# A change to a kernel

A Trainium2 kernel in raw Bass. Each change is traced through the code before it is run; then its result is given, and at the end why.

## The inputs

From the reference program:

~~~python
D_MODEL = 1024
BATCH = 1
SEQ = 512
DEPTH = 1
DEC_BATCH = 1
DEC_SEQ = 256
PAST_LEN = 128
GRID_W = 64
EPS = 1e-6
POOL_WIDTH = D_MODEL // 2
POOL_WINDOWS = (2, 4, 8, 16)
POOL_GROUPS = len(POOL_WINDOWS)
POOL_GROUP_DIM = POOL_WIDTH // POOL_GROUPS
HEAD_DIM = 64
N_Q_HEADS = 8
N_KV_HEADS = 2
GQA_GROUP = N_Q_HEADS // N_KV_HEADS
ATTN_WIDTH = N_Q_HEADS * HEAD_DIM
KV_WIDTH = N_KV_HEADS * HEAD_DIM
MIX_WIDTH = POOL_WIDTH + ATTN_WIDTH
IN_WIDTH = POOL_WIDTH + ATTN_WIDTH + 2 * KV_WIDTH
ROPE_HALF = HEAD_DIM // 2
ROPE_THETA = 10000.0
ATTN_SCALE = 1.0 / math.sqrt(HEAD_DIM)
Q_BLOCK = 128
PEER_HEADS = 8
PEER_NKEYS = 128
PEER_EXPERTS = PEER_NKEYS * PEER_NKEYS
PEER_KEY_DIM = 256
PEER_HALF = PEER_KEY_DIM // 2
PEER_TOPK = 16
PEER_CHUNK = 128
kernel_name = "hymba_pool_gqa_peer_encoder"
_drawn_inputs = setup_inputs
def setup_inputs(seed: int = 0) -> dict:
    key = jax.random.key(seed)
    ks = jax.random.split(key, 15)
    f32 = jnp.float32
    nrm = lambda k, shape, s: jax.random.normal(k, shape, f32) * s
    return {
        "x_prompt": nrm(ks[0], (BATCH, SEQ, D_MODEL), 1.0),
        "x_sample": nrm(ks[1], (DEC_BATCH, DEC_SEQ, D_MODEL), 1.0),
        "norm1_g": 1.0 + nrm(ks[2], (DEPTH, D_MODEL), 0.02),
        "w_in": nrm(ks[3], (DEPTH, D_MODEL, IN_WIDTH), D_MODEL ** -0.5),
        "pool_w": nrm(ks[4], (DEPTH, POOL_GROUPS, POOL_GROUP_DIM, POOL_GROUP_DIM), POOL_GROUP_DIM ** -0.5),
        "pool_scale": 1.0 + nrm(ks[5], (DEPTH, POOL_WIDTH), 0.02),
        "q_norm_g": 1.0 + nrm(ks[6], (DEPTH, HEAD_DIM), 0.02),
        "k_norm_g": 1.0 + nrm(ks[7], (DEPTH, HEAD_DIM), 0.02),
        "w_out": nrm(ks[8], (DEPTH, MIX_WIDTH, D_MODEL), MIX_WIDTH ** -0.5),
        "norm2_g": 1.0 + nrm(ks[9], (DEPTH, D_MODEL), 0.02),
        "peer_wq": nrm(ks[10], (DEPTH, D_MODEL, PEER_HEADS * PEER_KEY_DIM), D_MODEL ** -0.5),
        "peer_subkeys": nrm(ks[11], (DEPTH, PEER_HEADS, 2, PEER_NKEYS, PEER_HALF), PEER_HALF ** -0.5),
        "peer_u": nrm(ks[12], (DEPTH, PEER_EXPERTS, D_MODEL), D_MODEL ** -0.5),
        "peer_v": nrm(ks[13], (DEPTH, PEER_EXPERTS, D_MODEL), PEER_HEADS ** -0.5),
    }
def setup_inputs(seed=0):
    import zlib
    import numpy as np
    out = dict(_drawn_inputs(seed))
    spreads = {}
    factors = {'norm1_g': 2.779, 'pool_scale': 8.216, 'q_norm_g': 8.0, 'k_norm_g': 8.0, 'norm2_g': 21.362}
    for name, (base, spread) in spreads.items():
        noise = np.random.default_rng([zlib.crc32(name.encode()), seed]).standard_normal(out[name].shape)
        drawn = base * np.exp(spread * noise) if base else spread * noise
        out[name] = __import__('jax').numpy.asarray(drawn.astype(out[name].dtype))
    for name, factor in factors.items():
        out[name] = (out[name] * factor).astype(out[name].dtype)
    return out
~~~

## The kernel

This version passes the check below. Parts that the changes do not touch are left out, as marked.

~~~python
import numpy as np
from contextlib import ExitStack
import concourse.bass as bass
from concourse import mybir
P = 128
D = 1024
KD = D // P
SEQ_TILES = ((0, 4), (4, 2))
TT = 6
TOK = TT * P
HALF = TOK // 2
WC = 256
N_WIN, N_WOUT, HEADS = 5, 4, 8
N_W = N_WIN + N_WOUT + HEADS
QK = 640
K_COL, V_COL, POOL_COL = 512, 640, 768
ZW = 1280
NK = 128
TOPK = 16
EPS = 1e-6
LOWEST = -3.4028234663852886e38
GRID_W, ROPE_HALF, ROPE_THETA = 64, 32, 10000.0
WINDOWS = (2, 4, 8, 16)
DT = 4
NDEN, NSPA = DT * P, (TT - DT) * P
BLK = 32
NBLK = NDEN // BLK
SG = 4
NG_DEN = NDEN // SG
CH = 8
RING = 6
DOTS = 2 * NK
SBUF0 = 16512
ITEMS = 2 * DOTS
def group_slab(g):
    return 7 + g * 108 // NG_DEN
def topk_slab(q):
    return q * 90 // NK
def dots_by(e):
    return 4 * min(e + 1, 90) // 3 + 13 * max(e - 89, 0) // 4
def items_by(e):
    return min(ITEMS, dots_by(NK - 1) + (ITEMS - dots_by(NK - 1)) * (e + 1) // 125)
GELU_LATE = min(e for e in range(NK) if items_by(e) >= DOTS) + 2
class Steps:
    def __init__(self, eng, sem):
        self.eng, self.sem, self.n = eng, sem, 0
    def did(self, instruction):
        instruction.then_inc(self.sem, 1)
        self.n += 1
        return self.n
    def settle(self):
        self.eng.wait_ge(self.sem, self.n)
    def step(self, instruction):
        self.did(instruction)
        self.settle()
    def rewind(self):
        self.settle()
        self.eng.sem_inc(self.sem, -self.n)
        self.n = 0
def build(nc, io):
    F32, F32R, U32 = mybir.dt.float32, mybir.dt.float32r, mybir.dt.uint32
    ALU, ACT, AX = mybir.AluOpType, mybir.ActivationFunctionType, mybir.AxisListType
    ds = bass.ds
    ctx = ExitStack()
    with ctx:
        def sb(name, words, dt=F32):
            return ctx.enter_context(nc.sbuf_tensor(name, [P, words], dt))
        def sem(name):
            return ctx.enter_context(nc.semaphore(name))
        def at(name, word, words, dt=F32):
            return nc.alloc_sbuf_tensor_at(name, [P, words], dt, offset=SBUF0 + 4 * word)
        FTh_ = at("feat_hi", 0, 6144, F32R)
        FTl_ = at("feat_lo", 6144, 6144, F32R)
        Wr_ = at("w_raw", 12288, 4096)
        Wh_ = at("w_hi", 16384, 4096, F32R)
        Wl_ = at("w_lo", 20480, 4096, F32R)
        A_ = at("arena_a", 24576, 17664)
        B_ = at("arena_b", 42240, 5760)
        KV_ = at("keys_values", 48000, 3840, F32R)
        vecs = at("vecs", 51840, 20)
        ident = at("ident", 51864, P)
        iota = at("iota", 51992, P)
        poolw = at("poolw", 52120, 4 * P)
        st = at("stats", 52632, 384)
        iu = at("index_u32", 53016, 96, U32)
        SP_ = at("sparse", 48000, 3840)
        eidx_ = at("expert_ids", 48000 + 2816, 256, U32)
        ring_a, ring_b, ring_c = at("ring_a", 4096, 2048), at("ring_b", 6144 + 4096, 2048), at("ring_c", 16384, 2048)
        ua_hi, ua_lo = at("ua_hi", 24576 + 13312, 1024, F32R), at("ua_lo", 24576 + 14336, 1024, F32R)
        vh_ = at("v_hi_slots", 24576 + 4096, 4096, F32R)
        vla_, vlb_ = at("v_lo_slots_a", 24576 + 8192, 2048, F32R), at("v_lo_slots_b", 24576 + 15360, 2048, F32R)
        Gb_ = at("gates_b", 0, 4096)
        yf_ = at("y_final", 6144, 4096)
        ps = ctx.enter_context(nc.psum_tensor("ps", [P, 8, 512], F32))
        def view(buf, at, *shape):
            n = int(np.prod(shape))
            v = buf[:, at:at + n]
            if len(shape) == 2:
                return v.rearrange("p (a b) -> p a b", a=shape[0])
            if len(shape) == 3:
                return v.rearrange("p (a b c) -> p a b c", a=shape[0], b=shape[1])
            if len(shape) == 4:
                return v.rearrange("p (a b c d) -> p a b c d", a=shape[0], b=shape[1], c=shape[2])
            return v
        FTh, FTl = view(FTh_, 0, KD, TOK), view(FTl_, 0, KD, TOK)
        Wr, Wh, Wl = (view(w, 0, 2, KD, WC) for w in (Wr_, Wh_, Wl_))
# ... lines 107 to 133 left out
        def yt(t):
            return y[:, t, :] if t < DT else SP_[:, (t - DT) * D:(t - DT + 1) * D]
        FDh, FDl = view(FTh_, 0, KD, NDEN), view(FTl_, 0, KD, NDEN)
        FSh, FSl = view(FTh_, KD * NDEN, KD, NSPA), view(FTl_, KD * NDEN, KD, NSPA)
# ... lines 138 to 151 left out
        oh_g = view(A_, 15360, 4, SG, P)
        Gst = view(A_, 0, 2, NK, BLK)
        s_in = view(A_, 9216, 2, 2, P)
        gel = view(B_, 0, 3, NDEN)
# ... lines 156 to 163 left out
        CV = view(B_, 2944, HEADS, TOPK)
        IDX = view(B_, 3072, 2, P)
        CE = view(B_, 3328, HEADS, TOPK)
# ... lines 167 to 173 left out
        vl = [b[:, D * i:D * i + D] for b in (vla_, vlb_) for i in range(2)]
        G2 = [view(b, a, NBLK, CH, BLK) for b, a in ((B_, 1536), (Gb_, 0))]
        gel2 = view(Wr_, 0, 4, NDEN)
        Aw = view(A_, 12288, 2, NDEN)
        Ah, Al = view(Wl_, 0, 2, NDEN), view(Wl_, 1024, 2, NDEN)
        yf = view(yf_, 0, DT, D)
# ... lines 180 to 202 left out
        u_in = [sem(f"u_in{i}") for i in range(3)]
        u_hi, u_lo, h_mm, gelu_ok = (sem(n) for n in ("u_hi", "u_lo", "h_mm", "gelu_ok"))
        gel_out = [sem(f"gel_out{i}") for i in range(3)]
        s_load = [sem(f"s_load{i}") for i in range(2)]
# ... lines 207 to 214 left out
        v_in = [sem(f"v_in{i}") for i in range(4)]
        gel_in = [sem(f"gel_in{i}") for i in range(4)]
        G_in = [sem(f"G_in{i}") for i in range(2)]
        a_mul, a_hi, a_lo, v_hi, v_lo, a_mm, acc_done, acc_ev, done = (
            sem(n) for n in ("a_mul", "a_hi", "a_lo", "v_hi", "v_lo", "a_mm", "acc_done", "acc_ev", "done"))
        dve_step, zero_v = sem("dve_step"), sem("zero_v")
        score_tiles = (4, 5, 0, 1, 2, 3)
# ... lines 222 to 227 left out
        def groups_in(e):
            return [g for g in range(NG_DEN) if group_slab(g) == e]
        def quarters_in(e):
            return [q for q in range(NK) if topk_slab(q) == e]
        x_tiles = [io["x_prompt"][0, P * t:P * t + P, :] for t in range(4)] + \
                  [io["x_sample"][0, P * t:P * t + P, :] for t in range(2)]
# ... lines 234 to 241 left out
        NG = len(units) // 2
        NU = len(units)
        def pe_split_product(out, lh, ll, rh, rl, first, last):
            nc.tensor.matmul(out, lh, rh, start=first, stop=False)
            nc.tensor.matmul(out, lh, rl, start=False, stop=False)
            return nc.tensor.matmul(out, ll, rh, start=False, stop=last)
        block = ctx.enter_context(nc.Block())
        @block.sync
        def _(sp):
            def load_xt(k):
                sp.dma_start(xst[:, k, :], io["xT"][:, k, :]).then_inc(xt_in[k], 16)
            def load_w(n, slot):
                sp.dma_start(Wr[:, slot, :, :], io["w_all"][ds(n, 1), :, :, :].squeeze(0)).then_inc(w_in[slot], 16)
# ... lines 255 to 281 left out
            def load_u(e):
                sp.dma_start(ur[e % 3], io["uT"][e]).then_inc(u_in[e % 3], 16)
            sp.wait_ge(y_ev, 6 + 24)
            load_u(0)
            def load_scores(i):
                t, h = topk_tiles[i // 8], i % 8
                sp.dma_start(s_in[:, i % 2, :, :], s_dram[h, :, spilled[t], :].rearrange("p (a b) -> p a b", a=2)
                             ).then_inc(s_load[i % 2], 16)
# ... lines 290 to 303 left out
            for e in range(3):
                sp.wait_ge(u_lo, e + 1)
                load_u(e + 3)
            def store_g(b, piece):
                c0 = 4 * piece
                sp.dma_start(g_dram[c0:c0 + 4, :, b, :].rearrange("c p x -> p c x"),
                             Gst[:, b % 2, CH * c0:CH * (c0 + 4), :].rearrange("p (c e) t -> p c (e t)", c=4)
                             ).then_inc(g_out[b % 2], 16)
            def load_v(e):
                sp.dma_start(vr[:, e % 4, :], io["v"][e]).then_inc(v_in[e % 4], 16)
            def load_gel(e):
                sp.dma_start(gel2[:, e % 4, :], gel_dram[e]).then_inc(gel_in[e % 4], 16)
            def load_gates(c, piece):
                b0 = 4 * piece
                sp.dma_start(G2[c % 2][:, b0:b0 + 4, :, :],
                             g_dram[c, :, b0:b0 + 4, :].rearrange("p b (e t) -> p b e t", e=CH)
                             ).then_inc(G_in[c % 2], 16)
            v_first = group_slab(8 * NBLK - 9) + 6
            for e in range(NK):
                for q in quarters_in(e - 1):
                    i = q // 4
                    if q % 4 == 0 and i + 2 < 32:
                        sp.wait_ge(s_read, i + 1)
                        load_scores(i + 2)
# ... lines 328 to 347 left out
                if e + 6 < NK:
                    sp.wait_ge(u_lo, e + 4)
                    load_u(e + 6)
            for x in range(3):
# ... lines 352 to 358 left out
            for x in range(2):
                sp.wait_ge(a_mul, x + 1)
                load_gel(x + 4)
            for e in range(NK):
                if e + 6 < NK:
                    sp.wait_ge(a_mul, e + 3)
                    load_gel(e + 6)
                if e + 7 < NK:
                    sp.wait_ge(v_lo, e + 4)
                    load_v(e + 7)
                if e >= CH and e % CH < 4 and e // CH + 1 < NK // CH:
                    load_gates(e // CH + 1, e % CH)
                if e == CH + 1:
                    for t in range(DT):
                        sp.dma_start(yf[:, t, :], y_dram[t]).then_inc(y_in, 16)
            for s in range(2):
                sp.wait_ge(item_ok, ITEMS - 1 + s)
                sp.dma_start(out_tiles[DT + s], yt(DT + s)).then_inc(done, 16)
            for t in range(DT):
# ... lines 378 to 381 left out
        def _(act):
            act.sem_inc(exp_ok, 3)
            act.sem_inc(z_ev, 6)
            def w_split_hi(n):
                act.wait_ge(w_in[n % 2], 16 * (n // 2 + 1))
                if 2 <= n < 2 + N_WIN:
                    act.wait_ge(z_mm, 6 * (n - 1))
                elif n >= 2:
                    act.wait_ge(y_mm, 6 * (n - 1 - N_WIN))
                nc.scalar.activation(Wh[:, n % 2, :, :], Wr[:, n % 2, :, :], ACT.Copy).then_inc(w_hi, 1)
# ... lines 392 to 406 left out
            def z_out(c):
                for t in range(TT):
                    if c == 3 and t == 1:
                        act.wait_ge(var10, 1)
                        nc.scalar.activation(rs10, tmp10, ACT.Sqrt).then_inc(root10, 1)
                    act.wait_ge(z_mm, 6 * c + t + 1)
                    nc.scalar.activation(z[:, t, c * WC:(c + 1) * WC], ps[:, t, 0:WC], ACT.Copy,
                                         scale=rs1[:, t:t + 1]).then_inc(z_ev, 1)
# ... lines 415 to 418 left out
            def pooled_out(gi):
                for q, (t0, n) in enumerate(SEQ_TILES):
                    act.wait_ge(pool_mm, 2 * gi + q + 1)
                    if gi >= 2:
                        act.wait_ge(mix_mm, 2 * (gi - 2) + q + 1)
                    nc.scalar.activation(pooled[:, gi % 2, t0 * P:(t0 + n) * P], ps[:, q, 0:n * P],
                                         ACT.Copy).then_inc(pool_ev, 1)
            def mix_out(gi):
                for q, (t0, n) in enumerate(SEQ_TILES):
                    act.wait_ge(mix_mm, 2 * gi + q + 1)
                    nc.scalar.activation(FTh[:, 4 + gi, t0 * P:(t0 + n) * P], ps[:, 2 + q, 0:n * P], ACT.Copy,
                                         scale=pool_scale[:, gi:gi + 1]).then_inc(mix_hi, 1)
# ... lines 431 to 437 left out
            def take_pair(j):
                nc.scalar.activation(qTh, qT_all[:, ds(j, 1), :].squeeze(1), ACT.Copy).then_inc(q_hi, 1)
# ... lines 440 to 449 left out
            def pt_out(j, u):
                n = SEQ_TILES[units[u][0]][1]
                if u % 2 == 0:
                    act.wait_ge(pv_mm, j * NG + (u // 2 + 1))
                act.wait_ge(p_tr, j * NU + (u + 5))
                nc.scalar.activation(PTh[:, u // 2 % 2, 0:n, (u % 2) * P:(u % 2 + 1) * P],
                                     ps[:, 3 + u % 3, 0:n * P].rearrange("p (a b) -> p a b", a=n),
                                     ACT.Copy).then_inc(pt_hi, 1)
            def o_out(j, q):
                t0, n = SEQ_TILES[q]
                act.wait_ge(pv_mm, j * NG + (2 * q + 6))
                nc.scalar.activation(FTh[:, ds(j, 1), t0 * P:(t0 + n) * P].squeeze(1), ps[:, 6 + q, 0:n * P],
                                     ACT.Copy).then_inc(o_hi, 1)
            def pair(j, first=False):
# ... lines 464 to 466 left out
                for u, (q, hh, t) in enumerate(units):
# ... lines 468 to 474 left out
                    elif not first:
                        pt_out(j - 1, NU + u - 3)
                    if u in (0, 5) and not first:
                        o_out(j - 1, u // 5)
            pair(0, True)
# ... lines 480 to 507 left out
            def q_out(h, n):
                act.wait_ge(qp_mm, 4 * h + n + 1)
                dst = qpT[:, h % 2, n % 2, :]
                nc.scalar.activation(dst[:, NDEN:TOK] if n < 2 else dst[:, 0:NDEN],
                                     ps[:, n, 0:NSPA if n < 2 else NDEN], ACT.Copy).then_inc(qp_ev, 1)
            def score_out(h, i):
                t, b = score_tiles[i], 4 + (6 * h + i) % 4
                act.wait_ge(s_mm, 6 * h + i + 1)
                if i == 1 and h >= 2:
                    act.wait_ge(s_out[h % 2], 16 * (h // 2))
                dst = s_sb[:, h % 2, spilled[t], :] if t in spilled else s_early[:, h, t // 4, :]
                nc.scalar.activation(dst, ps[:, b, 0:256], ACT.Copy).then_inc(s_ev, 1)
            def u_split_hi(e):
                act.wait_ge(u_in[e % 3], 16 * (e // 3 + 1))
                nc.scalar.activation(uh[e % 3], ur[e % 3], ACT.Copy).then_inc(u_hi, 1)
# ... lines 523 to 562 left out
            def gates_out(g):
                b = g // 8
                act.wait_ge(g_mm, g + 1)
                if g % 8 == 0 and b >= 2:
                    act.wait_ge(g_out[b % 2], 64 * (b // 2))
                nc.scalar.activation(Gst[:, b % 2, :, (g % 8) * SG:(g % 8 + 1) * SG], G_ps[g % 2],
                                     ACT.Copy).then_inc(g_ev, 1)
            def exp_of(t):
                act.wait_ge(ce_ok, softmax_tiles.index(t) + 1)
                e = gts[:, t - DT, :, :] if t >= DT else CE
                nc.scalar.activation(e, e, ACT.Exp).then_inc(ce_exp, 1)
            def v_split_hi(e):
                act.wait_ge(v_in[e % 4], 16 * (e // 4 + 1))
                nc.scalar.activation(vh[:, e % 4, :], vr[:, e % 4, :], ACT.Copy).then_inc(v_hi, 1)
            def a_split_hi(e):
                act.wait_ge(a_mul, e + 1)
                nc.scalar.activation(Ah[:, e % 2, :], Aw[:, e % 2, :], ACT.Copy).then_inc(a_hi, 1)
            for e in range(NK):
                act.wait_ge(h_mm, e + 1)
# ... lines 582 to 599 left out
            def gelu_hid(chunk):
                act.wait_ge(item_ok, DOTS if chunk else 192)
                h_ = hid[:, 1, 64:P] if chunk else SP_[:, 2560:2752]
                nc.scalar.activation(h_, h_, ACT.Gelu).then_inc(hid_gelu, 1)
            for e in range(NK):
                if e >= 1:
                    act.wait_ge(a_mm, e)
                if e + 1 < NK:
                    a_split_hi(e + 1)
                if e + 3 < NK:
                    v_split_hi(e + 3)
                if e == 2:
                    gelu_hid(0)
                if e == GELU_LATE:
                    gelu_hid(1)
        @block.gpsimd
        def _(pool):
            for v in (Vh, Vl):
                nc.gpsimd.memset(v.bitcast(F32), 0.0).then_inc(zero_v, 1)
            steps = Steps(pool, rope_step)
            for t in range(TT):
                pool.wait_ge(zn_ok, t + 1)
                src = zn[:, t % 2, :].rearrange("p (g a i) -> p g a i", a=2, i=16)
                dst = qkr[:, t, :].rearrange("p (g a i) -> p g a i", a=2, i=16)
                ta = rt[:, 0, :].rearrange("p (h g i) -> p h g i", g=2, i=16)
                tb = rt[:, 1, :].rearrange("p (h g i) -> p h g i", g=2, i=16)
                c = cos[:, t, :, :].unsqueeze(1).to_broadcast([P, 10, 2, 16])
                s = sin[:, t, :, :].unsqueeze(1).to_broadcast([P, 10, 2, 16])
                def part(v, a):
                    return v[:, :, a, :].rearrange("p (h g) i -> p h g i", g=2)
                for first, second, op, o in ((c, s, ALU.subtract, 0), (s, c, ALU.add, 1)):
                    steps.did(nc.gpsimd.tensor_tensor(ta, part(src, 0), first, ALU.mult))
                    steps.step(nc.gpsimd.tensor_tensor(tb, part(src, 1), second, ALU.mult))
                    ins = nc.gpsimd.tensor_tensor(part(dst, o), ta, tb, op)
                    if o == 0:
                        steps.step(ins)
                    else:
                        ins.then_inc(rope_ok, 1)
                        pool.wait_ge(rope_ok, t + 1)
            def scale(j):
                for u, (q, hh, t) in enumerate(units):
                    n = SEQ_TILES[q][1]
                    pool.wait_ge(sum_inv, j * NU + (u + 1))
                    nc.gpsimd.tensor_tensor(Pb[:, u % 4, 0:n * P], Pb[:, u % 4, 0:n * P],
                                            rrec[:, u:u + 1].to_broadcast([P, n * P]), ALU.mult).then_inc(p_ok, 1)
            with pool.Fori(0, 4) as j:
                scale(j)
            pool.wait_ge(xn_tr, 8)
            pool.wait_ge(g2_in, 16)
            for s in range(2):
                nc.gpsimd.tensor_tensor(xg[:, s, :], xg[:, s, :], g2r, ALU.mult).then_inc(xg_ok, 1)
            v_rows = io["v"].rearrange("a b d -> (a b) d")
            def gather(n):
                m = n % DOTS
                if n < DOTS:
                    s, j = m // P, m % P
                    if j % TOPK == 0:
                        pool.wait_ge(ids_ok[s], j // TOPK + 1)
                else:
                    s, j = m % 2, m // 2
                if n >= RING:
                    pool.wait_ge(item_ok, n - RING + 1)
                nc.gpsimd.indirect_dma_start(
                    out=ring[n % RING], out_offset=None, in_=io["u_rows"] if n < DOTS else v_rows,
                    in_offset=bass.IndirectOffsetOnAxis(ap=eidx[:, s, j:j + 1], axis=0)).then_inc(row_in[n % RING], 16)
            def weigh(e):
                pool.wait_ge(gel_in[e % 4], 16 * (e // 4 + 1))
                if e % CH == 0:
                    pool.wait_ge(G_in[e // CH % 2], 64 * (e // CH // 2 + 1))
                if e >= 2:
                    pool.wait_ge(a_lo, e - 1)
                else:
                    pool.wait_ge(u_lo, NK)
                nc.gpsimd.tensor_tensor(
                    Aw[:, e % 2, :].rearrange("p (b t) -> p b t", t=BLK),
                    gel2[:, e % 4, :].rearrange("p (b t) -> p b t", t=BLK),
                    G2[e // CH % 2][:, :, e % CH, :], ALU.mult).then_inc(a_mul, 1)
            pool.wait_ge(qp_mm, 4 * HEADS)
            before_v = dots_by(NK - 1)
            for n in range(before_v + 2):
                if n == dots_by(NK - 3):
                    weigh(0)
                    weigh(1)
                gather(n)
            sent = before_v + 2
            for e in range(NK):
                if e + 2 < NK:
                    weigh(e + 2)
                while sent < min(ITEMS, items_by(e) + 3):
                    gather(sent)
                    sent += 1
        @block.vector
        def _(dve):
            dve.sem_inc(o_lo, 2)
            dve.sem_inc(pt_lo, 3)
            dve.sem_inc(y_ev, 6)
            tt, ts = nc.vector.tensor_tensor, nc.vector.tensor_scalar
            steps = Steps(dve, dve_step)
            def w_split_lo(n):
                dve.wait_ge(w_hi, n + 1)
                tt(Wl[:, n % 2, :, :], Wr[:, n % 2, :, :], Wh[:, n % 2, :, :].bitcast(F32),
                   ALU.subtract).then_inc(w_lo, 1)
            def newton(r, root, a, tmp, ok):
                dve.wait_ge(root, 1)
                steps.step(nc.vector.reciprocal(r, r))
                steps.step(tt(tmp[1], r, r, ALU.mult))
                steps.step(tt(tmp[1], tmp[1], a, ALU.mult))
                steps.step(ts(tmp[1], tmp[1], -0.5, 1.5, ALU.mult, ALU.add))
                return tt(r, r, tmp[1], ALU.mult)
            w_split_lo(0)
            for k in range(KD):
                dve.wait_ge(ft_hi, k + 1)
                nc.vector.scalar_tensor_tensor(FTl[:, k, :], xst[:, k, :], g1[:, k:k + 1],
                                               FTh[:, k, :].bitcast(F32), ALU.mult, ALU.subtract).then_inc(ft_lo, 1)
            w_split_lo(1)
            dve.wait_ge(sq1, TT)
            ts(tmp6, ss1, 1.0 / D, EPS, ALU.mult, ALU.add).then_inc(var1, 1)
            newton(rs1, root1, tmp6, (None, ss1), None).then_inc(rstd1_ok, 1)
            for n in range(2, 4):
                w_split_lo(n)
            dve.wait_ge(small_in, 16 * len(smalls))
            for t in range(TT):
                dve.wait_ge(z_ev, 6 + 12 + t + 1)
                steps.step(tt(zn[:, 0, :], z[:, t, 0:QK], z[:, t, 0:QK], ALU.mult))
                steps.step(nc.vector.tensor_reduce(ss10[:, 10 * t:10 * t + 10],
                                                   zn[:, 0, :].rearrange("p (h d) -> p h d", d=64), AX.X, ALU.add))
            ts(tmp10, ss10, 1.0 / 64, EPS, ALU.mult, ALU.add).then_inc(var10, 1)
            w_split_lo(4)
            steps.step(newton(rs10, root10, tmp10, (None, ss10), None))
            rq = rs10.rearrange("p (t h) -> p t h", h=10)
            steps.step(ts(rq[:, :, 0:8], rq[:, :, 0:8], 0.125, None, ALU.mult))
            for t in range(TT):
                if t >= 2:
                    dve.wait_ge(rope_ok, t - 1)
                steps.step(tt(zn[:, t % 2, :].rearrange("p (h d) -> p h d", d=64),
                              z[:, t, 0:QK].rearrange("p (h d) -> p h d", d=64),
                              rs10[:, 10 * t:10 * t + 10].unsqueeze(2).to_broadcast([P, 10, 64]), ALU.mult))
                tt(zn[:, t % 2, :], zn[:, t % 2, :], gqk, ALU.mult).then_inc(zn_ok, 1)
            w_split_lo(5)
            def mix_rest(gi):
                for q, (t0, n) in enumerate(SEQ_TILES):
                    dve.wait_ge(mix_hi, 2 * gi + q + 1)
                    nc.vector.scalar_tensor_tensor(
                        FTl[:, 4 + gi, t0 * P:(t0 + n) * P], ps[:, 2 + q, 0:n * P], pool_scale[:, gi:gi + 1],
                        FTh[:, 4 + gi, t0 * P:(t0 + n) * P].bitcast(F32), ALU.mult, ALU.subtract).then_inc(mix_lo, 1)
            for gi in range(3):
                mix_rest(gi)
            dve.wait_ge(v_parts, 1)
            tt(Vl2, z[:, :, V_COL:V_COL + P].rearrange("p t (a b) -> p t a b", a=2), Vh2.bitcast(F32),
               ALU.subtract).then_inc(v_parts, 1)
            for b, c in ((0, 512), (1, 256)):
                dve.wait_ge(k_hi, b + 1)
                tt(kTl[:, b * 512:b * 512 + c], ps[:, 4 + b, 0:c], kTh[:, b * 512:b * 512 + c].bitcast(F32),
                   ALU.subtract).then_inc(k_lo, 1)
            mix_rest(3)
            def row_max(j, u):
                n = SEQ_TILES[units[u][0]][1]
                dve.wait_ge(qk_mm, j * NU + (u + 1))
                nc.vector.tensor_reduce(nmax[:, u:u + 1], ps[:, u % 3, 0:n * P], AX.X, ALU.max,
                                        negate=True).then_inc(max_ok, 1)
            def pt_rest(j, u):
                n = SEQ_TILES[units[u][0]][1]
                g, cols = u // 2 % 2, slice((u % 2) * P, (u % 2 + 1) * P)
                dve.wait_ge(pt_hi, j * NU + (u + 1))
                tt(PTl[:, g, 0:n, cols], ps[:, 3 + u % 3, 0:n * P].rearrange("p (a b) -> p a b", a=n),
                   PTh[:, g, 0:n, cols].bitcast(F32), ALU.subtract).then_inc(pt_lo, 1)
            def o_rest(j, q):
                t0, n = SEQ_TILES[q]
                dve.wait_ge(o_hi, j * 2 + (q + 1))
                tt(FTl[:, ds(j, 1), t0 * P:(t0 + n) * P].squeeze(1), ps[:, 6 + q, 0:n * P],
                   FTh[:, ds(j, 1), t0 * P:(t0 + n) * P].squeeze(1).bitcast(F32), ALU.subtract).then_inc(o_lo, 1)
            def pair(j, first=False):
                dve.wait_ge(q_hi, j + 1)
                tt(qTl, qT_all[:, ds(j, 1), :].squeeze(1), qTh.bitcast(F32), ALU.subtract).then_inc(q_lo, 1)
                row_max(j, 0)
                for u in range(NU):
# ... lines 776 to 781 left out
                    elif not first:
                        pt_rest(j - 1, NU + u - 3)
                    if u in (0, 5) and not first:
                        o_rest(j - 1, u // 5)
            pair(0, True)
# ... lines 787 to 794 left out
            for c in range(N_WOUT):
                for t in range(TT):
                    dve.wait_ge(y_mm, 6 * c + t + 1)
                    cols = slice(c * WC, (c + 1) * WC)
                    tt(yt(t)[:, cols], yt(t)[:, cols], ps[:, t, 0:WC], ALU.add).then_inc(y_ev, 1)
                if c < 3:
                    w_split_lo(7 + c)
            dve.wait_ge(sq2, TT)
            ts(tmp6, ss2, 1.0 / D, EPS, ALU.mult, ALU.add).then_inc(var2, 1)
            newton(rs2, root2, tmp6, (None, ss2), None).then_inc(rstd2_ok, 1)
            for t in (5, 1, 3):
                dve.wait_ge(rstd2_ok, 1)
                ts(xs[:, t, :], yt(t), rs2[:, t:t + 1], None, ALU.mult).then_inc(xs_dve, 1)
            for i in range(16):
                k, n = i % 8, NSPA if i < 8 else NDEN
                hi, lo = (FSh, FSl) if i < 8 else (FDh, FDl)
                dve.wait_ge(xn_hi, i + 1)
                nc.vector.scalar_tensor_tensor(lo[:, k, :], ps[:, 4 + i % 4, 0:n], g2[:, k:k + 1],
                                               hi[:, k, :].bitcast(F32), ALU.mult, ALU.subtract).then_inc(xn_lo, 1)
            w_split_lo(10)
            def topk_0(s):
                for p in range(2):
                    steps.did(nc.vector.max(sv[:, p, 0:8], s[:, p, :]))
                steps.settle()
                for p in range(2):
                    steps.did(nc.vector.max_index(si_u[:, p, 0:8], sv[:, p, 0:8], s[:, p, :]))
                    steps.did(nc.vector.match_replace(s_cut[:, p, :], sv[:, p, 0:8], s[:, p, :], LOWEST))
                steps.settle()
                for p in range(2):
                    steps.did(nc.vector.max(sv[:, p, 8:16], s_cut[:, p, :]))
            def topk_1():
                steps.settle()
                for p in range(2):
                    steps.did(nc.vector.max_index(si_u[:, p, 8:16], sv[:, p, 8:16], s_cut[:, p, :]))
                steps.did(tt(comb.rearrange("p (a b) -> p a b", a=TOPK),
                             sv[:, 0, :].unsqueeze(2).to_broadcast([P, TOPK, TOPK]),
                             sv[:, 1, :].unsqueeze(1).to_broadcast([P, TOPK, TOPK]), ALU.add))
                steps.settle()
                steps.did(nc.vector.max(cvh[:, 0:8], comb))
                steps.did(nc.vector.tensor_copy(sif, si_u))
            def topk_2(cv):
                steps.settle()
                steps.did(nc.vector.max_index(ci_u[:, 0:8], cvh[:, 0:8], comb))
                steps.did(nc.vector.match_replace(comb_cut, cvh[:, 0:8], comb, LOWEST))
                steps.settle()
                steps.step(nc.vector.max(cvh[:, 8:16], comb_cut))
                steps.did(nc.vector.max_index(ci_u[:, 8:16], cvh[:, 8:16], comb_cut))
                steps.did(nc.vector.tensor_copy(cv, cvh))
            def topk_3(idx):
                steps.settle()
                steps.did(ts(jj_u[:, 0, :], ci_u, 4, None, ALU.logical_shift_right))
                steps.step(ts(jj_u[:, 1, :], ci_u, 15, None, ALU.bitwise_and))
                steps.step(nc.vector.tensor_copy(jf, jj_u))
                steps.step(tt(eq, jf.unsqueeze(3).to_broadcast([P, 2, TOPK, TOPK]),
                              iota[:, 0:TOPK].unsqueeze(1).unsqueeze(1).to_broadcast([P, 2, TOPK, TOPK]),
                              ALU.is_equal))
                steps.step(tt(eq, eq, sif.unsqueeze(2).to_broadcast([P, 2, TOPK, TOPK]), ALU.mult))
                steps.did(nc.vector.tensor_reduce(idx, eq, AX.X, ALU.add))
            def found(t, h):
                cols = slice(h * TOPK, (h + 1) * TOPK)
                return (CV[:, h, :], IDX[:, :, cols]) if t < DT else (cvs[:, t - DT, h, :], idxs[:, t - DT, :, cols])
            def expert_ids(t, h):
                s, cols = t - DT, slice(h * TOPK, (h + 1) * TOPK)
                steps.settle()
                nc.vector.scalar_tensor_tensor(eidx[:, s, cols], idxs[:, s, 0, cols], float(NK), idxs[:, s, 1, cols],
                                               ALU.mult, ALU.add).then_inc(ids_ok[s], 1)
            def topk_now(t, h):
                dve.wait_ge(s_ev, 6 * h + (1 if t == DT else 3))
                topk_0(s_early[:, h, t // 4, :].rearrange("p (a b) -> p a b", a=2))
                topk_1()
                topk_2(found(t, h)[0])
                topk_3(found(t, h)[1])
                if t >= DT:
                    expert_ids(t, h)
            def u_split_lo(e):
                dve.wait_ge(u_hi, e + 1)
                tt(ul[e % 3], ur[e % 3], uh[e % 3].bitcast(F32), ALU.subtract).then_inc(u_lo, 1)
            for h in range(HEADS):
                if h == 7:
# ... lines 874 to 876 left out
                if h + 11 < N_W:
                    dve.wait_ge(w_hi, h + 12)
                    tt(Wl[:, (h + 11) % 2, :, :], Wr[:, (h + 11) % 2, :, :],
                       Wh[:, (h + 11) % 2, :, :].bitcast(F32), ALU.subtract).then_inc(w_lo, 1)
                if h == 7:
# ... lines 882 to 884 left out
            def softmax_first(t):
                src, e = (cvs[:, t - DT, :, :], gts[:, t - DT, :, :]) if t >= DT else (CV, CE)
                if 1 <= t < DT:
                    dve.wait_ge(par_tr, t)
                tt(e, src, src[:, :, 0:1].to_broadcast([P, HEADS, TOPK]), ALU.subtract).then_inc(ce_ok, 1)
            def softmax_rest(t):
                e = gts[:, t - DT, :, :] if t >= DT else CE
                dve.wait_ge(ce_exp, softmax_tiles.index(t) + 1)
                steps.step(nc.vector.tensor_reduce(ssum8, e, AX.X, ALU.add))
                steps.step(nc.vector.reciprocal(srec8, ssum8))
                tt(e, e, srec8.unsqueeze(2).to_broadcast([P, HEADS, TOPK]), ALU.mult
                   ).then_inc(gts_ok if t >= DT else gate_ok, 1)
            def one_hots(g):
                t = g // 32
                dve.wait_ge(par_ev, t + 1)
                if g >= 4:
                    dve.wait_ge(g_mm, g - 3)
                c = (g % 32) * SG
                tt(oh_2[:, g % 4, :, :], iota[:, :].unsqueeze(1).to_broadcast([P, SG, P]),
                   par[:, t % 2, 1, c:c + SG].unsqueeze(2).to_broadcast([P, SG, P]), ALU.is_equal
                   ).then_inc(oh2_ok, 1)
            def take_params(t):
                dve.wait_ge(par_tr, t + 1)
                if t >= 2:
                    dve.wait_ge(ohg_ok, 32 * (t - 1))
                nc.vector.tensor_copy(par[:, t % 2, :, :],
                                      ps[:, 6, 0:384].rearrange("p (a b) -> p a b", a=3)).then_inc(par_ev, 1)
            def quarter(q):
                i, part = q // 4, q % 4
                t, h = topk_tiles[i // 8], i % 8
                if part == 0:
                    dve.wait_ge(s_load[i % 2], 16 * (i // 2 + 1))
                    topk_0(s_in[:, i % 2, :, :])
                    dve.sem_inc(s_read, 1)
                elif part == 1:
                    topk_1()
                elif part == 2:
                    topk_2(found(t, h)[0])
                else:
                    if h == 0 and t < DT:
                        dve.wait_ge(par_tr, t)
                    topk_3(found(t, h)[1])
                    if t >= DT:
                        expert_ids(t, h)
            def dot(n):
                s, j = n // P, n % P
                dve.wait_ge(row_in[n % RING], 16 * (n // RING + 1))
                nc.vector.scalar_tensor_tensor(ring[n % RING], ring[n % RING], 1.0, xg[:, s, :], ALU.mult, ALU.mult,
                                               accum_out=hid[:, s, j:j + 1]).then_inc(item_ok, 1)
            def weighted_add(n):
                s, j = n % 2, (n - DOTS) // 2
                dve.wait_ge(row_in[n % RING], 16 * (n // RING + 1))
                if n >= DOTS + 2:
                    dve.wait_ge(item_ok, n - 1)
                nc.vector.scalar_tensor_tensor(yt(DT + s), ring[n % RING], hid[:, s, j:j + 1], yt(DT + s),
                                               ALU.mult, ALU.add).then_inc(item_ok, 1)
            def weights_of(chunk):
                dve.wait_ge(gts_ok, 2)
                dve.wait_ge(hid_gelu, chunk + 1)
                flat = SP_[:, 2304 + 192:2560] if chunk else SP_[:, 2304:2304 + 192]
                h_ = SP_[:, 2560 + 192:2816] if chunk else SP_[:, 2560:2560 + 192]
                steps.step(tt(h_, h_, flat, ALU.mult))
            def v_split_lo(e):
                dve.wait_ge(v_hi, e + 1)
                tt(vl[e % 4], vr[:, e % 4, :], vh[:, e % 4, :].bitcast(F32), ALU.subtract).then_inc(v_lo, 1)
            def a_split_lo(e):
                dve.wait_ge(a_hi, e + 1)
                tt(Al[:, e % 2, :], Aw[:, e % 2, :], Ah[:, e % 2, :].bitcast(F32), ALU.subtract).then_inc(a_lo, 1)
            softmax_first(0)
            softmax_first(4)
            dve.wait_ge(xg_ok, 2)
            n = 0
            for e in range(NK):
                if e + 3 < NK:
                    u_split_lo(e + 3)
                for g in groups_in(e + 2):
                    one_hots(g)
                for t in softmax_tiles:
                    if softmax_step[t] == e:
                        softmax_first(t)
                    if t < DT and flip_slab[t] == e:
                        take_params(t)
                if 124 <= e < 127:
                    if e == 124:
                        dve.wait_ge(g_mm, NG_DEN)
                    v_split_lo(e - 124)
                for q in quarters_in(e):
                    quarter(q)
                    if n < dots_by(e):
                        dot(n)
                        n += 1
                while n < dots_by(e):
                    if n == dots_by(NK - 1) - 3:
                        a_split_lo(0)
                    dot(n)
                    n += 1
                for t in softmax_tiles:
                    if max(softmax_step[t], 0) == e:
                        softmax_rest(t)
            for e in range(NK):
                if e + 1 < NK:
                    a_split_lo(e + 1)
                if e == GELU_LATE + 3:
                    weights_of(1)
                for k in range(n, items_by(e)):
                    if k < DOTS:
                        dot(k)
                    else:
                        if k == DOTS:
                            weights_of(0)
                        weighted_add(k)
                    if k == n and e + 3 < NK:
                        v_split_lo(e + 3)
                n = items_by(e)
            dve.wait_ge(y_in, 16 * DT)
            for i in range(2 * DT):
                t, cols = i // 2, slice((i % 2) * 512, (i % 2 + 1) * 512)
                dve.wait_ge(acc_done, i + 1)
                tt(yf[:, t, cols], yf[:, t, cols], ps[:, (i + 4) % 8, :], ALU.add).then_inc(acc_ev, 1)
        @block.tensor
        def _(pe):
            mm = nc.tensor.matmul
            pe.sem_inc(p_tr, 4)
            pe.sem_inc(pv_mm, 2)
            pe.wait_ge(w_lo, 1)
            for k in range(KD):
                pe.wait_ge(ft_lo, k + 1)
                for t in range(TT):
                    last = pe_split_product(ps[:, t, 0:WC], FTh[:, k, t * P:(t + 1) * P], FTl[:, k, t * P:(t + 1) * P],
                                            Wh[:, 0, k, :], Wl[:, 0, k, :], k == 0, k == KD - 1)
                    if k == KD - 1:
                        last.then_inc(z_mm, 1)
            with pe.Fori(1, N_WIN) as c:
                pe.wait_ge(w_lo, c + 1)
                for t in range(TT):
                    pe.wait_ge(z_ev, c * 6 + (t + 1))
                    for k in range(KD):
                        last = pe_split_product(
                            ps[:, t, 0:WC], FTh[:, k, t * P:(t + 1) * P], FTl[:, k, t * P:(t + 1) * P],
                            Wh[:, ds(c % 2, 1), k, :].squeeze(1), Wl[:, ds(c % 2, 1), k, :].squeeze(1),
                            k == 0, k == KD - 1)
                    last.then_inc(z_mm, 1)
            def windows(gi):
                pe.wait_ge(band_in[gi % 2], 16 * (gi // 2 + 1))
                for q, (t0, n) in enumerate(SEQ_TILES):
                    if gi:
                        pe.wait_ge(pool_ev, 2 * (gi - 1) + q + 1)
                    for t in range(n):
                        srcs = [(s, 3 if s < t else 4 if s > t else 0 if t == 0 else 2 if t == n - 1 else 1)
                                for s in range(max(t - 1, 0), min(t + 2, n))]
                        for m, (s, kind) in enumerate(srcs):
                            last = mm(ps[:, q, t * P:(t + 1) * P],
                                      z[:, t0 + s, POOL_COL + gi * P:POOL_COL + (gi + 1) * P],
                                      band[:, gi % 2, kind, :], start=m == 0, stop=m == len(srcs) - 1)
                    last.then_inc(pool_mm, 1)
            def group_map(gi):
                for q, (t0, n) in enumerate(SEQ_TILES):
                    pe.wait_ge(pool_ev, 2 * gi + q + 1)
                    if gi:
                        pe.wait_ge(mix_lo, 2 * (gi - 1) + q + 1)
                    mm(ps[:, 2 + q, 0:n * P], poolw[:, gi * P:(gi + 1) * P],
                       pooled[:, gi % 2, t0 * P:(t0 + n) * P], start=True, stop=True).then_inc(mix_mm, 1)
            pe.wait_ge(z_ev, 6 + 30)
            pe.wait_ge(small_in, 16 * len(smalls))
            windows(0)
            def flip_qk(r):
                pe.wait_ge(rope_ok, TT)
                if r == 2:
                    pe.wait_ge(k_lo, 2)
                elif r >= 3:
                    pe.wait_ge(q_ev, 2 * (r - 2))
                col = K_COL if r == 0 else (r - 1) * P
                for t in range(TT):
                    last = nc.tensor.transpose(ps[:, 4 + 2 * (r % 2) + t // 4, (t % 4) * P:(t % 4 + 1) * P],
                                               qkr[:, t, col:col + P], ident[:, :])
                last.then_inc(qk_tr, 1)
# ... lines 1061 to 1074 left out
            def scores(j, u):
                q, hh, t = units[u]
                t0, n = SEQ_TILES[q]
                rows, cols = slice(64 * hh, 64 * hh + 64), slice((t0 + t) * P, (t0 + t + 1) * P)
                keys = slice(t0 * P, (t0 + n) * P)
                pe.wait_ge(exp_ok, j * NU + (u + 1))
                pe_split_product(ps[:, u % 3, 0:n * P], qTh[rows, cols], qTl[rows, cols], kTh[rows, keys],
                                 kTl[rows, keys], True, True).then_inc(qk_mm, 1)
            def flip(j, u):
                n = SEQ_TILES[units[u][0]][1]
                pe.wait_ge(p_ok, j * NU + (u + 1))
                pe.wait_ge(pt_lo, j * NU + (u + 1))
                for s in range(n):
                    last = nc.tensor.transpose(ps[:, 3 + u % 3, s * P:(s + 1) * P],
                                               Pb[:, u % 4, s * P:(s + 1) * P], ident[:, :])
                last.then_inc(p_tr, 1)
            def values(j, g):
                q, hh, t = units[2 * g]
                t0, n = SEQ_TILES[q]
                pe.wait_ge(pt_lo, j * NU + (2 * g + 5))
                pe.wait_ge(o_lo, j * 2 + (q + 1))
                feats = slice(64 * hh, 64 * hh + P)
                for s in range(n):
                    last = pe_split_product(ps[:, 6 + q, t * P:(t + 2) * P], Vh[:, t0 + s, feats],
                                            Vl[:, t0 + s, feats], PTh[:, g % 2, s, :], PTl[:, g % 2, s, :],
                                            hh == s == 0, hh == 1 and s == n - 1)
                last.then_inc(pv_mm, 1)
            def pair(j, first=False):
# ... lines 1103 to 1105 left out
                for u in range(NU):
# ... lines 1107 to 1110 left out
                    elif not first:
                        flip(j - 1, NU - 1)
                    if u in (1, 3) and not first:
                        values(j - 1, NG - 2 + u // 2)
                    if u >= 5 and u % 2 == 1:
                        values(j, u // 2 - 2)
            pair(0, True)
# ... lines 1118 to 1146 left out
            def key_scores(h, i):
                t, n = score_tiles[i], 6 * h + i
                if n >= 4:
                    pe.wait_ge(s_ev, n - 3)
                for p in range(2):
                    last = mm(ps[:, 4 + n % 4, p * P:(p + 1) * P], qpT[:, h % 2, p, t * P:(t + 1) * P],
                              skT[:, 2 * h + p, :], start=True, stop=True)
                last.then_inc(s_mm, 1)
            for h in range(HEADS):
                ws = (9 + h) % 2
                pe.wait_ge(w_lo, h + 10)
                for n in range(4):
# ... lines 1159 to 1167 left out
                    last.then_inc(qp_mm, 1)
                    if n == 0 and h:
                        pe.wait_ge(qp_ev, 4 * h)
                        for i in range(2, 6):
# ... lines 1172 to 1179 left out
            def gate_table(g):
                pe.wait_ge(oh2_ok, g + 1)
                pe.wait_ge(ohg_ok, g + 1)
                if g >= 2:
                    pe.wait_ge(g_ev, g - 1)
                for n in range(SG):
                    last = mm(ps[:, 4 + g % 2, n * P:(n + 1) * P], oh_2[:, g % 4, n, :], oh_g[:, g % 4, n, :],
                              start=True, stop=True)
                last.then_inc(g_mm, 1)
            def flip_params(t):
                if t == 0:
                    pe.wait_ge(s_ev, 6 * HEADS)
                else:
                    pe.wait_ge(par_ev, t)
                pe.wait_ge(gate_ok, t + 1)
                for n in range(2):
                    nc.tensor.transpose(ps[:, 6, n * P:(n + 1) * P], IDX[:, n, :], ident[:, :])
                nc.tensor.transpose(ps[:, 6, 2 * P:3 * P], B_[:, 3328:3456], ident[:, :]).then_inc(par_tr, 1)
            for e in range(NK):
                pe.wait_ge(u_lo, e + 1)
                if e >= 4:
                    pe.wait_ge(gelu_ok, e - 3)
                for k in range(KD):
                    last = pe_split_product(ps[:, e % 4, :], uh[e % 3][:, k, :], ul[e % 3][:, k, :],
                                            FDh[:, k, :], FDl[:, k, :], k == 0, k == KD - 1)
                    if k == 3 and groups_in(e):
                        gate_table(groups_in(e)[0])
                    if k == 5:
# ... lines 1208 to 1215 left out
            for e in range(NK):
                pe.wait_ge(a_lo, e + 1)
                pe.wait_ge(v_lo, e + 1)
                for i in range(2 * DT):
                    t, cols = i // 2, slice((i % 2) * 512, (i % 2 + 1) * 512)
                    if e == 0 and i == 4:
                        pe.wait_ge(gelu_ok, NK)
                    last = pe_split_product(ps[:, (i + 4) % 8, :], Ah[:, e % 2, t * P:(t + 1) * P],
# ... lines 1224 to 1229 left out
def tables():
# ... lines 1231 to 1237 left out
    for g, w in enumerate(WINDOWS):
        m = np.zeros((n, n), f)
        for t in range(n):
            lo, hi = max(t - w // 2, 0), min(t + w - w // 2, n)
            m[lo:hi, t] = f(1.0) / f(hi - lo)
            m[t, t] -= f(1.0)
# ... lines 1244 to 1246 left out
    return dict(ident=np.eye(P, dtype=f), iota=np.tile(np.arange(P, dtype=f), (P, 1)),
                rope=np.ascontiguousarray(rope), band=band)
def kernel(**inputs):
# ... lines 1250 to 1260 left out
    data = dict(
# ... lines 1262 to 1265 left out
        gqk=np.concatenate([np.tile(a["q_norm_g"][0], 8), np.tile(a["k_norm_g"][0], 2)]),
# ... lines 1267 to 1277 left out
    io = {k: nc.dram_tensor("in_" + k, v.shape, f32, kind="ExternalInput").ap() for k, v in data.items()}
    scratch = dict(s_dram=(HEADS, P, 4, 256), g_dram=(NK // CH, P, NBLK, CH * BLK), gel_dram=(NK, P, NDEN), y_dram=(DT, P, D))
    io.update({k: nc.dram_tensor(k, s, f32, kind="Internal").ap() for k, s in scratch.items()})
    outs = dict(y_prompt=(1, 512, D), y_sample=(1, 256, D))
    io.update({k: nc.dram_tensor(k, s, f32, kind="ExternalOutput").ap() for k, s in outs.items()})
    build(nc, io)
    r = run(nc, [{"in_" + k: v for k, v in data.items()}], core_ids=[0])
    return tuple(r.results[0][k] for k in outs)
~~~

## The check

Each version is built for the chip and then run in the instruction-level simulator with its race detector on. The run must end, and the outputs must be finite and agree with the reference within bounds. A version can fail by a data race, a semaphore race, a deadlock, NaN or inf, wrong values, a read of memory that it has not written, or a refusal by the build. The simulator fills memory that was never written with NaN and refuses most reads of bytes that still belong to an earlier tile. The race detector takes semaphore waits and drains, with what follows from them, as order. Queue order serves between TensorE's matmuls and transposes, except in the row-tile case below; on another engine it does not order a compute instruction's write after an earlier compute instruction's read, whatever the distance. It also counts as data races, when nothing orders them, two engines on one PSUM bank and 32-partition quadrant, reads included; two matmuls from different row tiles of one tiling mode into one bank and quadrant; and two Pool instructions in which different Q7 cores both read or both write the same 16 partitions, the cores being counted from each operand's start partition. A wait on an engine's compute instruction covers its earlier compute instructions. Most reads of SBUF or PSUM bytes last written under another tensor's name are refused, padding included.

## Change 1, to the kernel above

~~~diff
--- before.py
+++ after.py
@@ -662,29 +662,12 @@
                 nc.gpsimd.indirect_dma_start(
                     out=ring[n % RING], out_offset=None, in_=io["u_rows"] if n < DOTS else v_rows,
                     in_offset=bass.IndirectOffsetOnAxis(ap=eidx[:, s, j:j + 1], axis=0)).then_inc(row_in[n % RING], 16)
-            def weigh(e):
-                pool.wait_ge(gel_in[e % 4], 16 * (e // 4 + 1))
-                if e % CH == 0:
-                    pool.wait_ge(G_in[e // CH % 2], 64 * (e // CH // 2 + 1))
-                if e >= 2:
-                    pool.wait_ge(a_lo, e - 1)
-                else:
-                    pool.wait_ge(u_lo, NK)
-                nc.gpsimd.tensor_tensor(
-                    Aw[:, e % 2, :].rearrange("p (b t) -> p b t", t=BLK),
-                    gel2[:, e % 4, :].rearrange("p (b t) -> p b t", t=BLK),
-                    G2[e // CH % 2][:, :, e % CH, :], ALU.mult).then_inc(a_mul, 1)
             pool.wait_ge(qp_mm, 4 * HEADS)
             before_v = dots_by(NK - 1)
             for n in range(before_v + 2):
-                if n == dots_by(NK - 3):
-                    weigh(0)
-                    weigh(1)
                 gather(n)
             sent = before_v + 2
             for e in range(NK):
-                if e + 2 < NK:
-                    weigh(e + 2)
                 while sent < min(ITEMS, items_by(e) + 3):
                     gather(sent)
                     sent += 1
@@ -947,6 +930,15 @@
             def v_split_lo(e):
                 dve.wait_ge(v_hi, e + 1)
                 tt(vl[e % 4], vr[:, e % 4, :], vh[:, e % 4, :].bitcast(F32), ALU.subtract).then_inc(v_lo, 1)
+            def weigh(e):
+                dve.wait_ge(gel_in[e % 4], 16 * (e // 4 + 1))
+                if e >= 2:
+                    dve.wait_ge(a_lo, e - 1)
+                if e % CH == 0:
+                    dve.wait_ge(G_in[e // CH % 2], 64 * (e // CH // 2 + 1))
+                tt(Aw[:, e % 2, :].rearrange("p (b t) -> p b t", t=BLK),
+                   gel2[:, e % 4, :].rearrange("p (b t) -> p b t", t=BLK), G2[e // CH % 2][:, :, e % CH, :],
+                   ALU.mult).then_inc(a_mul, 1)
             def a_split_lo(e):
                 dve.wait_ge(a_hi, e + 1)
                 tt(Al[:, e % 2, :], Aw[:, e % 2, :], Ah[:, e % 2, :].bitcast(F32), ALU.subtract).then_inc(a_lo, 1)
@@ -974,6 +966,9 @@
                         dot(n)
                         n += 1
                 while n < dots_by(e):
+                    if n == dots_by(NK - 3):
+                        weigh(0)
+                        weigh(1)
                     if n == dots_by(NK - 1) - 3:
                         a_split_lo(0)
                     dot(n)
@@ -995,6 +990,8 @@
                         weighted_add(k)
                     if k == n and e + 3 < NK:
                         v_split_lo(e + 3)
+                    if k == n and e + 2 < NK:
+                        weigh(e + 2)
                 n = items_by(e)
             dve.wait_ge(y_in, 16 * DT)
             for i in range(2 * DT):
~~~

### Trace

1. Hunks in order.
   - Pool: `weigh` is removed. It read `gel2` and `G2`, wrote `Aw`, waited on `gel_in`, `G_in`, `a_lo` and `u_lo`, and incremented `a_mul`.
   - Pool: the calls `weigh(0)`, `weigh(1)` (at gather `dots_by(NK - 3)`) and `weigh(e + 2)` are removed.
   - DVE: `weigh` is defined with the same operands and without `u_lo >= NK`.
   - DVE: `weigh(0)` and `weigh(1)` are called in the dots loop when `n == dots_by(NK - 3)`.
   - DVE: `weigh(e + 2)` is called inside `for k in range(n, items_by(e))`, under `if k == n and e + 2 < NK`.

2. Constants. `DOTS` = 256 and `ITEMS` = 512.
   - `dots_by(122)` = 120 + 13*33//4 = 120 + 107 = 227.
   - `dots_by(123)` = 120 + 442//4 = 230.
   - `dots_by(124)` = 120 + 455//4 = 233.
   - `dots_by(125)` = 120 + 117 = 237.
   - `dots_by(126)` = 120 + 481//4 = 240.
   - `dots_by(127)` = 120 + 494//4 = 243.

3. Do `weigh(0)` and `weigh(1)` get issued? The last quarter has slab 127*90//128 = 89, so at e = 126 only the `while` loop advances n. It starts with n = 237 = `dots_by(125)`, so both calls are issued once. `a_split_lo(0)` follows at n = 240, in e = 127. It waits `a_hi >= 1`, which needs `a_mul >= 1`, already issued. The order is sound.

4. Operand legality. All three tensors are fp32 in SBUF and start at partition 0, with matching shapes [P, 16, 32]. `tensor_tensor` multiply on VectorE takes these. The quadrant condition does not arise.

5. Removed wait `u_lo >= NK`. Does `weigh(0)`, writing `Aw` at `A_` words 12288 to 13311, hit memory still read by the u phase? The views `ur` and `ul` are in left-out lines, so an overlap is assumed possible.
   - ACT reads of `ur`: DVE has waited `u_hi >= 128` in `u_split_lo(127)` at e = 124.
   - DVE's own reads: `u_split_lo(127)` precedes dot 230 in the queue. Before `weigh(0)`, dot 236 waited for its row. Gather 236 waited `item_ok >= 236 - 6 + 1 = 231`, which is dot 230 completed, and with it everything earlier on DVE.
   - The DVE reads are therefore ordered by that chain through Pool and the DMA. If matmuls read bytes there, the printed lines do not show it.

6. `Aw` reuse. `weigh(e + 2)` writes slot e%2. The slot's last readers are `a_split_hi(e)` on ACT and `a_split_lo(e)` on DVE. `dve.wait_ge(a_lo, e + 1)` covers the second, and that instruction itself waited `a_hi >= e + 1`, covering the first. For e = 0, `weigh(2)` waits `a_lo >= 1`, met by `a_split_lo(0)` from the first loop. For e = 60, `weigh(62)` waits 61, met by `a_split_lo(60)`, issued in trip 59. The DVE wait on its own semaphore never looks ahead.

7. `Aw` read after write on one engine. The Trainium skill says VectorE's drain does not make a same-engine read-after-write safe. `a_split_lo(e)` waits `a_hi >= e + 1`; ACT had waited `a_mul >= e + 1` before that increment. The write is complete through the chain.

8. Input buffers. `load_gel(e + 6)` fills slot (e + 2)%4 after `a_mul >= e + 3`, so after `weigh(e + 2)`. `load_gates` for chunk 2 starts at SP trip 8 after `a_mul >= 11`, so weights 0 to 7 are finished with `G2[0]`. The semaphore has a single incrementing engine, as before.
   - Can DVE block on loads that need DVE? `weigh(e + 2)` needs the load in SP trip e - 4. Before it SP has waited at most `a_mul >= e - 1` and `v_lo >= e - 1`, both issued earlier on DVE. No cycle there.
   - The first loads stand in left-out lines 328 to 347. The work they would plausibly follow, the u phase, has all its DVE splits issued by e = 124, but those lines cannot be judged.

9. Removed from Pool: its waits on `gel_in`, `G_in`, `a_lo` and `u_lo` go. Could a gather now overwrite a ring slot early? Each gather from n = 6 still waits `item_ok >= n - 5`, which covers the last reader of the ring slot. Closed for slots already in use.

10. Is `weigh(e + 2)` issued on every trip of the main loop? The call needs k == n to occur, so the range must be non-empty. `items_by(e)` = min(512, 243 + 269*(e + 1)//125).
    - e = 0: 243 + 2 = 245. The range is 243 to 244; k = 243 issues `weigh(2)`.
    - e = 1: 243 + 538//125 = 247. k = 245 issues `weigh(3)`.
    - e = 62: 243 + 16947//125 = 243 + 135 = 378; e = 61 gives 243 + 133 = 376. k = 376 issues `weigh(64)`.
    - e = 124: 243 + 269 = 512; e = 123 gives 243 + 33356//125 = 243 + 266 = 509. k = 509 issues `weigh(126)`.
    - e = 125: min(512, 243 + 33894//125 = 514) = 512 with n = 512. `range(512, 512)` is empty, yet `e + 2` = 127 < 128 requires a call. `weigh(127)` is not issued.
    - e = 126 and 127: e + 2 is 128 or more, so nothing is due.
    The neighbouring `v_split_lo(e + 3)` has its last due trip at e = 124 (slot for 127), where the range still holds items. The new call is due one trip later.

11. Consequence. `a_mul` receives 2 + 125 = 127 increments, for experts 0 to 126. ACT at e = 126 runs `a_split_hi(127)`, which does `act.wait_ge(a_mul, 128)`. No other printed line increments `a_mul`. DVE at e = 126 runs `a_split_lo(127)`, waiting `a_hi >= 128`, which that ACT instruction would give. TensorE at e = 127 waits `a_lo >= 128`. The output accumulators never finish, and DVE, ACT and TensorE remain waiting.

12. Does the stall come on every schedule? SP's last `a_mul` wait is at e = 121 for `a_mul >= 124`, which is met, so the run advances to the final slab. The missing instruction is fixed by Python counts at build time, independent of timing.

13. Weighing. The moved accesses are ordered by `a_lo`, `a_hi`, `gel_in`, `G_in` and the `item_ok` chain. The dropped `u_lo` wait is the only place with a possible race, and the visible DVE part of it is covered. The missing `weigh(127)` is certain, leaving `a_mul` at 127 against a wait for 128. The forecast is a hang.

Verdict before the run: it deadlocks (chance of passing: 2 in 100).

### Result

The version deadlocked.

~~~text
DeadlockException: Deadlock detected!
simulate(): machine quiescent with 7 timeline(s) still parked — deadlock:
  The program has branches, so an instruction said to be still to come may never run.
  Core 0: ACT is stuck at I-5082 (Activation, kernel.py:579): a_mul (Sem227) is 127 and must be >= 128. Everything found on this core that adds to it has run; DVE I-12484 (TensorTensor, kernel.py:939) is the last in program order.
  Core 0: PE is stuck at I-22309 (EventSemaphore, just before kernel.py:245): a_lo (Sem229) is 127 and must be >= 128. DVE I-12494 (TensorTensor, kernel.py:944) would add 1, but DVE is stuck at it.
  Core 0: SP is stuck at I-1449 (DMACopy, kernel.py:379): acc_ev (Sem234) is 0 and must be >= 2. DVE I-12497 (TensorTensor, kernel.py:1000) would add 1, but comes 2 instructions after I-12494, where DVE is stuck; 7 more instructions would add to it.
  Core 0: DVE is stuck at I-12494 (TensorTensor, kernel.py:944): a_hi (Sem228) is 127 and must be >= 128. ACT I-5082 (Activation, kernel.py:579) would add 1, but ACT is stuck at it.
  Core 0: PL is stuck at I-22348 (EventSemaphore, just after kernel.py:662): barrier_Pool_Activation_PE_DVE_SP_gather (Sem96) is 0 and must be >= 4. ACT I-22339 (Drain, just after kernel.py:579) would add 1, but comes 2 instructions after I-5082, where ACT is stuck; 3 more instructions would add to it.
~~~

## Trying a fix

Steps 10 and 11 found this fault: `weigh(127)` is never issued, so ACT I-5082 sees `a_mul` at 127 against 128, and DVE I-12494 then lacks `a_hi` 128. A repair can issue `weigh(e + 2)` even when `range(n, items_by(e))` is empty; `v_split_lo(e + 3)` needs no such change.

~~~diff
--- before.py
+++ after.py
@@ -991,6 +991,6 @@
                     if k == n and e + 3 < NK:
                         v_split_lo(e + 3)
-                    if k == n and e + 2 < NK:
-                        weigh(e + 2)
+                if e + 2 < NK:
+                    weigh(e + 2)
                 n = items_by(e)
             dve.wait_ge(y_in, 16 * DT)
~~~

The call now runs once per trip for e = 0 to 125, so `a_mul` reaches 2 + 126 = 128. `weigh(e + 2)` still follows `a_split_lo(e + 1)`, and the items before it wait on nothing that it provides. `weigh(127)` needs `a_lo` 126 and a load sent after `a_mul` 124, both met. The remaining risk is a race from the dropped `u_lo` wait or in left-out lines, which the deadlock might have hidden; it looks small. Chance of passing: 88 in 100.

The patched version passed the check.

The pass confirms the cure: `a_mul` reaches 128, and no race behind the deadlock showed; the patched version was not run on a chip. It adds no wait and keeps the move to DVE, giving up only the place right after each trip's first item, since the call now follows all of them. `v_split_lo(e + 3)` still hangs on `k == n`, harmless with these counts. Dropping `u_lo >= NK` was not tested alone.

## Why change 1 failed

The rule is a count fixed at build time: a call due in a trip may not depend on the first item of a range that is empty in that trip. Before the change, Pool called `weigh(e + 2)` directly in its `for e in range(NK)` loop, independent of items.

A chip would hang too (not run): no further increment exists, and the Trainium skill's page on debugging hangs lists unsatisfiable semaphore waits as a cause.

The trace in hindsight. Step 10 decided it by testing e = 125, and step 11 turned the empty range into a count. Step 8 checks only the gel load: from `weigh(16)` on, when `e + 2` is a multiple of 8, `weigh(e + 2)` also needs the last gate piece, which SP loads in trip e - 3 after `a_mul >= e` and `v_lo >= e + 1`, both issued earlier on DVE, so there is still no cycle.

Two places rested on left-out lines. Step 5 could not see what matmuls might read under `Aw`, and step 8 could not see the first gel, gate and v loads. In the printed lines `u_lo >= NK` says only that the DVE splits up to `u_split_lo(127)`, with what they waited for, are done, and step 5's chain through `item_ok` gives that too. The patched version moves only the call in the main loop and keeps the new `weigh` without that wait, so its pass settles both doubts for the simulator, not for the chip. Neither showed a second fault there.

To carry over. When a once-per-trip call is moved under a first-item test of an inner loop, check that the inner range holds an item in every trip in which the call is due, the last one included; here `weigh(e + 2)` was due one trip later than its neighbour `v_split_lo(e + 3)`.
